# A change to a kernel

A Trainium2 kernel in Tile. Each change is traced through the code before it is run; then its result is given, and at the end why.

## The inputs

From the reference program:

~~~python
D_MODEL = 1024
BATCH = 1
SEQ = 512
DEPTH = 2
N_EVEN = (DEPTH + 1) // 2
N_ODD = DEPTH // 2
M_WIDTH = D_MODEL // 2
M_HEADS = 4
M_HEAD_DIM = M_WIDTH // M_HEADS
M_CONV = 4
QKV_BLOCK = 4
M_CHUNK = 64
S_WIDTH = D_MODEL // 2
S_GROUP = 16
S_GROUPS = S_WIDTH // S_GROUP
S_STATE = 64
DT_MIN = 1e-3
DT_MAX = 1e-1
IN_EVEN = 2 * M_WIDTH + S_WIDTH
MIX_EVEN = M_WIDTH + S_WIDTH
H_EXPAND = 128
H_HEADS = D_MODEL // H_EXPAND
H_WIDTH = H_HEADS * H_EXPAND
H_CHUNK = 64
IN_ODD = 4 * H_WIDTH
D_FF = -(-8 * D_MODEL // (3 * 256)) * 256
EPS = 1e-6
kernel_name = 'hybrid_mlstm_s5_hgrn2_trunk'
~~~

The reference program's inputs, by name, type and shape:

~~~text
x: float32 [1, 512, 1024]
norm_g: float32 [2, 4, 1024]
ab_w_in: float32 [1, 1024, 1536]
ab_conv_w: float32 [1, 4, 512]
ab_conv_b: float32 [1, 512]
ab_wq: float32 [1, 128, 4, 4]
ab_wk: float32 [1, 128, 4, 4]
ab_wv: float32 [1, 128, 4, 4]
ab_w_if: float32 [1, 1536, 8]
ab_b_if: float32 [1, 8]
ab_mh_gain: float32 [1, 512]
ab_skip: float32 [1, 512]
ab_a_re: float32 [1, 32, 64]
ab_a_im: float32 [1, 32, 64]
ab_log_dt: float32 [1, 32]
ab_b_re: float32 [1, 32, 64, 16]
ab_b_im: float32 [1, 32, 64, 16]
ab_c_re: float32 [1, 32, 16, 64]
ab_c_im: float32 [1, 32, 16, 64]
ab_d: float32 [1, 512]
ab_w_glu: float32 [1, 512, 512]
ab_b_glu: float32 [1, 512]
ab_w_out: float32 [1, 1024, 1024]
c_w_in: float32 [1, 1024, 4096]
c_lb_raw: float32 [2, 1024]
c_g_gain: float32 [1, 1024]
c_w_out: float32 [1, 1024, 1024]
ffn_w1: float32 [2, 1024, 2816]
ffn_w3: float32 [2, 1024, 2816]
ffn_w2: float32 [2, 2816, 1024]
~~~

## The kernel

This version passes the check below. Parts that the changes do not touch are left out, as marked.

~~~python
from contextlib import ExitStack
import numpy as np
import concourse.bacc as bacc
import concourse.bass as bass
import concourse.tile as tile
from concourse import mybir
from concourse.bass_utils import run_bass_kernel_spmd
F32 = mybir.dt.float32
F32R = mybir.dt.float32r
BF16 = mybir.dt.bfloat16
AF = mybir.ActivationFunctionType
ALU = mybir.AluOpType
PSUM = bass.MemoryType.PSUM
T = 512
D = 1024
KD = 8
EPS = 1e-6
WARM = 9
# ... lines 19 to 24 stand in the diff
ORDER = "f0 q0 f1 q1 v0 f2 q2 f3 q3 g0 g1 v1 f4 q4 f5 q5 g2 f6 q6 g3 f7 q7 g4 g5 g6 g7".split()
ENDS = (27, 95, 135)
ELSEWHERE = [i + j for i in ENDS for j in range(3)]
BANKS = {"mm": 4, "s": 2, "m": 2}
def table(**k):
    r, o = {}, 0
    for n, w in k.items():
# ... lines 32 to 37 left out
class Sched:
    def __init__(self, nc):
        self.nc = nc
        self.fr = dict(pe=0.0, v=0.0, a=0.0, g=0.0, d=0.0)
# ... lines 42 to 46 left out
        self.alone = False
    def spawn(self, gen, wake=0.0, prio=1):
        self.n += 1
        self.tasks.append([wake, prio, self.n, gen, None, None, 0.0])
    SLACK = 1.8
    def on(self, eng, t=0.0):
        return ["v" if eng == "tt" and self.alone else eng.replace("tt", "g"), t]
    def signal(self, key, t):
        self.ev[key] = t
    def run(self):
        while self.tasks:
            now = self.fr["pe"]
            best = None
            for t in self.tasks:
                if t[4] is not None:
# ... lines 62 to 65 left out
                w = max(t[0], t[6], 0.0 if t[5] is None else self.fr[t[5]] - self.SLACK)
                key = (max(w, now), t[1], w, t[2])
                if best is None or key < best[0]:
                    best = (key, t, w)
            if best is None:
                raise RuntimeError("tasks wait for " + str([t[4] for t in self.tasks]))
            t = best[1]
            self.fr["pe"], self.w = best[0][0], best[2]
            self.cur = t
# ... lines 75 to 94 left out
        self.fr[eng] = s + cost
# ... lines 96 to 103 left out
    def mm(self, out, lhsT, rhs, start=True, stop=True, after=0.0, beside=False):
        p = 4 if lhsT.dtype == F32 else 1
        n = 12 if beside else max(self._n(out), 32 * p)
        self.nc.tensor.matmul(out, lhsT=lhsT, rhs=rhs, start=start, stop=stop, skip_group_check=True)
        return self._go("pe", after, p * n / 2400.0 + 0.003)
    def tp(self, out, in_, ident, after=0.0):
        self.nc.tensor.transpose(out, in_, ident)
        return self._go("pe", after, 0.107)
    def act(self, out, in_, func=AF.Copy, scale=1.0, bias=0.0, after=0.0):
        x = (0 if isinstance(scale, float) else 0.093) + (0 if isinstance(bias, float) else 0.093)
        t = self.SETS.get(func, self.table)
        if t != self.table:
            self.table = t
            self.nc.scalar.preload_act_table_set(t)
            self.fr["a"] = max(self.fr["a"], self.w) + 1.29
        self.nc.scalar.activation(out=out, in_=in_, func=func, scale=scale, bias=bias)
        return self._go("a", after, self._n(out) / 1200.0 + 0.08 + x)
    def tt(self, out, in0, in1, op, after=0.0, eng="v"):
        n = self._n(out)
        if eng == "v" or self.alone and op != ALU.pow:
            self.nc.vector.tensor_tensor(out=out, in0=in0, in1=in1, op=op)
            return self._go("v", after, n / 960.0 + 0.07)
        self.nc.gpsimd.tensor_tensor(out=out, in0=in0, in1=in1, op=op)
        return self._go("g", after, n * (0.00176 if op == ALU.mult and len(in0.shape) > 2 else 0.0022) + (0.2 + 0.17 * n if op == ALU.pow else 0.1))
    def ts(self, out, in0, s1, op0, s2=None, op1=ALU.bypass, after=0.0, eng="v"):
        n = self._n(out)
        e = self.nc.vector if eng == "v" else self.nc.gpsimd
        e.tensor_scalar(out=out, in0=in0, scalar1=s1, scalar2=s2, op0=op0, op1=op1)
        return self._go(eng, after, n / 1530.0 + (0.065 if isinstance(s1, float) else 0.12) if eng == "v" else n * 0.00096 + 0.1)
    def stt(self, out, in0, scalar, in1, op0, op1, after=0.0):
        self.nc.vector.scalar_tensor_tensor(out=out, in0=in0, scalar=scalar, in1=in1, op0=op0, op1=op1)
        return self._go("v", after, self._n(out) / 960.0 + 0.13)
    def scan(self, out, d0, d1, op0, op1, after=0.0):
        self.nc.vector.tensor_tensor_scan(out, d0, d1, 0.0, op0, op1)
        return self._go("v", after, self._n(out) / 480.0 + 0.07)
    def zero(self, out, value=0.0):
        self.nc.gpsimd.memset(out, value)
        return self._go("g", 0.0, self._n(out) * 0.0009 + 0.05)
    def dma(self, out, in_, after=0.0, mb=0.0):
# ... lines 143 to 145 left out
class Weights:
# ... lines 147 to 150 left out
        self.S, self.pool, self.chunks = S, pool, chunks
        self.raw, self.t, self.place = {}, {}, {}
        self.used = 0
        self.bias = 0.5
    def load(self, i, after=0.0):
# ... lines 156 to 159 left out
        r = self.pool.tile([128, 1024], F32, name="wraw", tag="wraw", bufs=self.RB)
        ts = []
# ... lines 162 to 167 left out
    def task(self):
        S = self.S
        ring = []
        for i in range(len(self.chunks)):
# ... lines 172 to 190 left out
            r, n, ts = self.raw.pop(i)
            for j, (c, t) in enumerate(zip(self.pieces(i, n), ts)):
                if t > S.fr["pe"]:
                    yield t
                t1 = S.act(h[:, c], r[:, c], after=t)
# ... lines 196 to 212 left out
class Kernel:
    def __init__(self, ctx, tc, a, out):
        self.ctx, self.tc, self.nc, self.a, self.out = ctx, tc, tc.nc, a, out
        self.S = Sched(tc.nc)
        self.cst = ctx.enter_context(tc.tile_pool(name="cst", bufs=1))
        self.per = ctx.enter_context(tc.tile_pool(name="per", bufs=1))
        self.wp = ctx.enter_context(tc.tile_pool(name="wp", bufs=1))
        self.ps = ctx.enter_context(tc.tile_pool(name="ps", bufs=4, space=PSUM))
        self.nbank = dict.fromkeys(BANKS, 0)
        self.X = self.per.tile([128, KD, 516], F32, name="X")
        self.Y = self.per.tile([128, KD, T], F32, name="Y")
# ... lines 224 to 237 left out
    def alloc(self, tag):
        return (yield from self.allocs(tag, 1))[0]
    def allocs(self, tag, count):
        n0 = self.nbank[tag]
        self.nbank[tag] += count
        r = []
        for n in range(n0, n0 + count):
            if n >= BANKS[tag]:
                yield ("free", tag, n - BANKS[tag])
            r.append((self.ps.tile([128, 512], F32, name=f"b{tag}{n}", tag=tag, bufs=BANKS[tag]), ("free", tag, n)))
# ... lines 248 to 259 left out
    def pt(self, tag, shape=(128, 512), dt=F32, bufs=1):
        return self.per.tile(list(shape), dt, name=tag, tag=tag, bufs=bufs)
    def consts(self):
        S, nc, c = self.S, self.nc, self.cst
# ... lines 264 to 274 left out
        self.tx = [0.0] * KD
        t1 = S.dma(p1, a["p1"], mb=0.1)
        self.t1 = t1
# ... lines 278 to 280 left out
        def late():
# ... lines 282 to 285 left out
            t = S.dma(self.setb.rearrange("p (r x) -> p r x", r=2)[:, :, 0:512],
                      a["s5bc"].rearrange("p (r x) -> p r x", r=2), mb=0.52)
            S.signal("setb", t)
# ... lines 289 to 295 left out
        S.spawn(late(), prio=0)
        S.nc.scalar.preload_act_table_set(S.SETS[AF.Sin])
        S.table = S.SETS[AF.Sin]
        self.mean = c.tile([128, 1], F32, name="mean")
        self.one = c.tile([128, 1], F32, name="one")
        self.mhalf = c.tile([128, 4], F32, name="mhalf")
        z = self.pt("xl7")
        S.zero(z)
        ps = self.ps.tile([128, 512], F32, name="warm", tag="m", bufs=BANKS["m"])
        for _ in range(WARM):
            S.mm(ps, z[:, 0:128].bitcast(F32R), z.bitcast(F32R))
# ... lines 307 to 321 stand in the diff
        t = S.ts(r[:, :nt], ps[:, :nt], EPS, ALU.add, after=t)
        self.free(key)
        t = S.tt(q[:, :nt], r[:, :nt], self.mhalf[:, :nt], ALU.pow, after=t, eng="g")
        return q, t
    def rstd_rows(self, q, nt, tag, strided=False, after=0.0):
        S = self.S
        yield "p2"
        yield after
        ps, key = yield from self.alloc("m")
        for i in range(nt):
            t = S.mm(ps[:, 128 * i:128 * i + 128], q[:, i:i + 1].to_broadcast([128, 128]), self.ident, after=after)
        yield t
        if tag is None:
            return ps[:, :128 * nt], t
        rb = self.pt(tag) if isinstance(tag, str) else tag
        if strided:
            t = S.act(rb.rearrange("p (c s) -> p s c", s=nt), ps[:, :128 * nt].rearrange("p (s c) -> p s c", s=nt),
                      after=t)
        else:
            t = S.act(rb, ps[:, :128 * nt], after=t)
        self.free(key)
        return rb, t
    def prod(self, ps, chunk, xh, xl, ks, cols, first=True, last=True, kofs=0):
        S = self.S
# ... lines 346 to 348 left out
        for j, k in enumerate(ks):
# ... lines 350 to 353 left out
            S.mm(ps, h[:, w, :], xl[k][:, cols], start=False, stop=False)
            t = S.mm(ps, l[:, w, :], xh[k][:, cols], start=False, stop=z)
            yield t
    def full(self, xh, xl, nk, evac, need=None, k0=0):
        S = self.S
        i = self.W.take()
        yield ("w", i)
        ps, key = yield from self.alloc("mm")
        if need is None:
            for t in self.prod(ps, i, xh, xl, range(k0, k0 + nk), slice(0, T), kofs=k0):
                yield 0
        else:
            for k in range(nk):
                yield need[k]
                for t in self.prod(ps, i, xh, xl, [k0 + k], slice(0, T), first=k == 0, last=k == nk - 1, kofs=k0):
                    yield 0
        self.W.release(i)
        S.spawn(self.evac(evac(ps, slice(0, T), t), key), wake=t, prio=1.3)
    def start4(self, evacs, ready):
        S = self.S
# ... lines 374 to 393 left out
    def out_phase(self, xh, xl, nk, src, dst, gi=None, nxt=None, need=None, k0=0):
        S = self.S
# ... lines 396 to 406 left out
        acc, accs = None, []
        self.fin = [None] * KD
        def ev(ps, cols, t, m):
# ... lines 410 to 413 left out
            alone = m >= KD - (2 if nxt is None else 1) if hf else False
# ... lines 415 to 423 left out
            elif not alone:
                sq = self.pt(f"n{2 + m % 2}")
                t = S.act(sq[:, cols], self.y[m][:, cols], AF.Square, after=t)
                t = S.tt(acc[:, cols], acc[:, cols], sq[:, cols], ALU.add, after=t, eng="v" if m >= KD - 2 else "g")
            else:
                sq = self.rj if m == KD - 1 else self.pt("n4")
# ... lines 430 to 452 left out
    def junction(self, accs, cols, gi, nxt):
        S = self.S
# ... lines 455 to 457 left out
        rb, t = yield from self.rstd_rows(q, 2, self.rj[:, cols] if nxt or not hf else None, after=t)
# ... lines 459 to 470 left out
        for k in range(KD + 2):
            yield t
            if k < KD:
                if hf == 0:
                    self.xh[k] = self.pt(f"xh{k}", dt=F32R)
                    self.xl[k] = self.pt(f"xl{k}", dt=F32R)
                tmp = self.jt[k % 4 // 2][:, 256 * (k % 2):256 * (k % 2) + 256]
                tk[k] = S.stt(tmp, self.y[k][:, cols], self.ng[:, l, i, k:k + 1], rb, ALU.mult, ALU.mult, after=t)
            if 0 < k <= KD:
                j = k - 1
                xk = self.x[j][:, cols]
                tmp = self.jt[j % 4 // 2][:, 256 * (j % 2):256 * (j % 2) + 256]
                tk[j] = S.tt(xk, xk, tmp, ALU.add, after=tk[j])
# ... lines 484 to 486 left out
            t = max(t, S.fr["v"] - 0.6)
        S.signal(("half", gi), t)
        if hf == 1:
            S.spawn(self.prenorm(nxt), wake=max(S.fr["g"], S.fr["v"], self.tsq))
    def finish(self, rb, cols, t):
        S = self.S
        for k in range(0, KD, 2):
            tk = []
            for j in (k, k + 1):
                yield t
                xk, tmp = self.x[j][:, cols], self.fin[j][:, cols]
                tk.append((xk, tmp, S.tt(tmp, self.y[j][:, cols], rb, ALU.mult, after=t)))
            for (xk, tmp, t1), eng in zip(tk, "gg" if k == 2 else "gv"):
                t1 = S.tt(xk, xk, tmp, ALU.add, after=t1, eng=eng)
            S.dma(self.out[:, k:k + 2, cols], self.X[:, k:k + 2, cols], after=max(S.fr["g"], t1), mb=0.26)
            t = max(t, S.fr["v"] - 0.6)
    def operand(self, k, cols, nxt, tk):
        S = self.S
        xk = self.x[k][:, cols]
        h, l = self.xh[k][:, cols], self.xl[k][:, cols]
        g = self.ng[:, nxt[0], nxt[1], k:k + 1]
        t1 = S.act(h, xk, scale=g, after=tk)
        if k == 0:
            S.act(self.acc2[:, cols], xk, AF.Square, after=tk)
        else:
            sq = self.pt(f"n{2 + k % 2}")
            self.tsq = S.act(sq[:, cols], xk, AF.Square, after=tk)
            if k < KD - 1 or not cols.start:
                S.tt(self.acc2[:, cols], self.acc2[:, cols], sq[:, cols], ALU.add, after=self.tsq)
        def low():
            t2 = S.stt(l, xk, g, h.bitcast(F32), ALU.mult, ALU.subtract, after=t1)
            if k == KD - 1 and cols.start:
                self.tsq = S.tt(self.acc2[:, cols], self.acc2[:, cols], sq[:, cols], ALU.add, after=self.tsq)
            S.signal((nxt, k, cols.start // 256), t2)
        return low
    def startup(self, nxt):
# ... lines 523 to 529 stand in the diff
            h = self.xh[k] = self.pt(f"xh{k}", dt=F32R)
            l = self.xl[k] = self.pt(f"xl{k}", dt=F32R)
            t = S.act(h, self.x[k], scale=g, after=self.tx[k])
            yield t
            t = S.stt(l, self.x[k], g, h.bitcast(F32), ALU.mult, ALU.subtract, after=t)
            S.signal((nxt, k, 1), t)
            S.spawn(self.square(k, nxt), prio=1.05)
# ... lines 537 to 559 stand in the diff
        self.rb = rb
        S.signal(("rb", nxt), t)
    def ffn(self, l, nxt):
        S = self.S
        me = (l, 2)
        with_pool = self.tc.tile_pool(name=f"ffn{l}", bufs=1)
        fp = with_pool.__enter__()
# ... lines 567 to 570 left out
        def ev1(j):
            def f(ps, cols, t):
                yield ("rb", me)
                a1 = fp.tile([128, T], F32, name="a1", tag="a1", bufs=3)
                t = S.tt(a1, ps, self.rb, ALU.mult, after=t)
# ... lines 576 to 580 left out
        def ev3(j, pos):
            def f(ps, cols, t):
                yield ("rb", me)
                a3 = fp.tile([128, T], F32, name="a3", tag="a3", bufs=2)
                t = S.tt(a3, ps, self.rb, ALU.mult, after=t)
# ... lines 586 to 590 left out
                t1 = S.act(gh[j], a3, after=t)
                yield t1
                t = S.tt(gl[j], a3, gh[j].bitcast(F32), ALU.subtract, after=t1)
# ... lines 594 to 596 left out
        for p, nk in enumerate(PARTS):
# ... lines 598 to 600 left out
            if p == 0:
                yield from self.start4(todo[:4], me)
                todo = todo[4:]
            for e in todo:
                yield from self.full(self.xh, self.xl, KD, e)
# ... lines 606 to 610 left out
        S, c = self.S, self.cst
# ... lines 612 to 627 left out
    def mixer1(self, nxt):
        S = self.S
        me = (1, 0)
        pool = self.tc.tile_pool(name="mix1", bufs=1)
        fp = pool.__enter__()
# ... lines 633 to 672 left out
        def evg(h):
            def f(ps, cols, t):
# ... lines 675 to 689 left out
                t1 = S.act(oh[h], a, after=t)
# ... lines 691 to 700 left out
        def gates():
            for h in range(8):
# ... lines 703 to 712 left out
                t1 = S.act(d, a, AF.Ln, after=t)
# ... lines 714 to 741 left out
        def head(h, em, d, b, dec, t4, t6):
# ... lines 743 to 766 left out
            st = w2("st", 1, (128, 8, 128))
# ... lines 768 to 771 left out
            for c in (0, 1, 3, 5, 2, 4, 6):
                pp = slice(64 * (c % 2), 64 * (c % 2) + 64)
# ... lines 774 to 796 left out
            sq = self.pt("n6")
# ... lines 798 to 820 left out
        S.spawn(gates(), prio=1)
        S.spawn(heads(), prio=1)
        ev = dict(f=evf, q=evq, g=evg)
        for o in ORDER[4:]:
# ... lines 825 to 829 left out
            for j in range(4):
# ... lines 831 to 834 left out
                for kk, t_ in order if j < 3 else sorted(order, key=lambda o: o[1]):
                    k = 2 * j + kk
                    ps, key = bs[t_]
                    c = slice(128 * t_, 128 * t_ + 128)
                    S.mm(ps, self.xh[k][:, c], wh[:, 512 * kk:512 * kk + 512], start=k == 0, stop=False, after=tw)
                    S.mm(ps, self.xh[k][:, c], wl[:, 512 * kk:512 * kk + 512], start=False, stop=False)
                    t = S.mm(ps, self.xl[k][:, c], wh[:, 512 * kk:512 * kk + 512], start=False, stop=k == KD - 1)
                    yield 0
                    if k == KD - 1:
                        S.spawn(self.evac(evv(t_, n)(ps, None, t), key), wake=t)
                self.W.release(i)
        def put():
            yield ("hd", 7)
            for j, tags in enumerate((("v0", "v1"), ("v2", "v3"), ("st", "xw"))):
                self.W.put(ENDS[2] + j, fp, tags, D)
        S.spawn(put())
        yield from self.out_phase(oh, ol, KD, None, None, (1, 1), nxt, need=[("out1", h) for h in range(8)])
        pool.__exit__(None, None, None)
    def angle(self, r, th, k):
        S = self.S
        S.ts(k, th, 1.0 / TWO_PI, ALU.mult, MAGIC, ALU.add)
        S.ts(k, k, MAGIC, ALU.subtract)
        S.stt(r, k, -C1, th, ALU.mult, ALU.add)
        S.stt(r, k, -C2, r, ALU.mult, ALU.add)
        S.stt(r, k, -C3, r, ALU.mult, ALU.add)
    def sincos(self, sn, cs, r, k, outs=None):
        S = self.S
        S.ts(r, r, 6.28, ALU.min, -6.28, ALU.max)
        t = S.act(k, r, AF.Sin, scale=0.5, after=S.fr["v"])
        t = S.act(sn, r, AF.Sin, scale=0.25, after=t)
        yield t
        S.stt(cs, k, -2.0, k, ALU.mult, ALU.mult, after=t)
        S.stt(sn, sn, -2.0, sn, ALU.mult, ALU.mult)
        S.ts(sn, sn, 2.0, ALU.mult, 2.0, ALU.add)
        for so, co, e in outs or [(sn, cs, None)]:
            c = (slice(None),) * 2 + (e,) if outs else slice(None)
            S.ts(co, cs[c], 1.0, ALU.add)
            S.tt(so, sn[c], k[c], ALU.mult)
    def s5_setup(self, fp):
        S, nc = self.S, self.nc
        w = lambda n, sh: fp.tile(list(sh), F32, name=n)
        tmp = [fp.tile([128, 512], F32, name=f"set{i}", tag=f"t{i}") for i in (2, 3, 4)]
        par = self.p1("s5").rearrange("p (i g) -> p i g", i=3)
        bri = self.setb[:, 0:512].rearrange("p (r g e) -> p r g e", r=2, g=16)
# ... lines 879 to 887 stand in the diff
        sm = w("s5sm", (128, 14, 16))
        dt, th, mag, r, k, sn, cs, ar, ai, x1, x2, gr, gi, rho = [sm[:, i, :] for i in range(14)]
        are, aim = par[:, 0], par[:, 1]
        nc.vector.memset(k, float(np.float32(np.e)))
        def exp(o, x):
            t = S.tt(o, k, x, ALU.pow, after=max(td, S.fr["v"]), eng="g")
            S.ts(x2, x, float(1.0 - np.float32(np.e) / np.e), ALU.mult, 1.0, ALU.add)
# ... lines 895 to 913 stand in the diff
        yield from exp(mag, x1)
        yield S.on("v")
        self.angle(r, th, ar)
        yield S.on("v")
        yield from self.sincos(sn, cs, r, k)
        yield S.on("v")
# ... lines 920 to 923 left out
        S.tt(ar, mag, cs, ALU.mult)
        S.tt(ai, mag, sn, ALU.mult)
        yield S.on("v")
        S.ts(x1, ar, -1.0, ALU.add)
        S.tt(gi, ai, are, ALU.mult)
        S.tt(gr, x1, are, ALU.mult)
        S.tt(x1, x1, aim, ALU.mult)
        S.tt(cs, ai, aim, ALU.mult)
        yield S.on("v")
        S.tt(gi, gi, x1, ALU.subtract)
# ... lines 934 to 941 stand in the diff
        S.ts(k, r, 12288.0, ALU.add)
        S.ts(k, k, 12288.0, ALU.subtract)
        S.tt(x1, r, k, ALU.subtract)
        ei = self.sel[:, 32:56].unsqueeze(1).broadcast_to([128, 16, 24])
        b24 = lambda z: z.unsqueeze(2).broadcast_to([128, 16, 24])
        yield S.on("v")
        S.tt(q24, b24(k), ei, ALU.mult)
        S.ts(k24, q24, 1.0 / TWO_PI, ALU.mult, MAGIC, ALU.add)
        yield S.on("v")
        S.ts(k24, k24, MAGIC, ALU.subtract)
        S.stt(r24, k24, -C1, q24, ALU.mult, ALU.add)
        yield S.on("v")
        S.tt(q24, b24(x1), ei, ALU.mult)
        S.stt(r24, k24, -C2, r24, ALU.mult, ALU.add)
# ... lines 956 to 972 stand in the diff
        g1 = gr.unsqueeze(2).broadcast_to([128, 16, 16])
        g2 = gi.unsqueeze(2).broadcast_to([128, 16, 16])
        S.tt(A1, g1, bri[:, 0], ALU.mult)
        S.tt(B1, g2, bri[:, 1], ALU.mult)
        yield S.on("v")
        S.tt(A2, g1, bri[:, 1], ALU.mult)
        S.tt(B2, g2, bri[:, 0], ALU.mult)
        yield S.on("v")
# ... lines 981 to 988 stand in the diff
            p, q = pc[:, :, :, (e - 1) // 2], pc[:, :, :, e // 2]
            S.tt(x1, p[:, 0], q[:, 0], ALU.mult)
            S.tt(x2, p[:, 1], q[:, 1], ALU.mult)
            S.tt(cs, p[:, 0], q[:, 1], ALU.mult)
            yield S.on("v")
            S.tt(dt, p[:, 1], q[:, 0], ALU.mult)
            S.tt(pc[:, 0, :, e], x1, x2, ALU.subtract)
            t = S.tt(pc[:, 1, :, e], cs, dt, ALU.add)
            S.act(pb[:, :, :, 3 - e], pc[:, :, :, e - 1], after=t)
        S.tt(rho, mag, mag, ALU.mult)
# ... lines 999 to 1021 stand in the diff
        kd = self.tts[:, 1024:1536].rearrange("p (g u q) -> p g u q", g=16, u=2)
        ci = [cri[:, 0].rearrange("p g e -> p (g e)"), nci]
        S.ts(nci, cri[:, 1].rearrange("p g e -> p (g e)"), -1.0, ALU.mult)
        self.WB = [[None] * 4, [None] * 4]
        def turn(q, t):
            yield "p2"
            for i in range(2):
                wb = fp.tile([128, 4, 128], F32, name=f"WB{i}{q}", tag=f"S{1 + i}{q}")
                self.WB[i][q] = wb
                ps, key = yield from self.alloc("s")
                for p in range(4):
                    tp = S.tp(ps[:, 128 * p:128 * p + 128], m1[i][q][:, p, :], self.ident, after=t)
                yield tp
                S.act(wb, ps.rearrange("p (g x) -> p g x", x=128), after=tp)
                self.free(key)
            S.signal(("WB", q), S.fr["a"] + 0.2)
            ps, key = yield from self.alloc("s")
            for p in range(4):
                c = slice(64 * q + 32 * (p // 2), 64 * q + 32 * (p // 2) + 32)
                o = ps[32 * p:32 * p + 32, 0:128]
                S.mm(o, ci[0][:, c], m1[0][q][:, p, :], start=True, stop=False, beside=p > 0)
                tp = S.mm(o, ci[1][:, c], m1[1][q][:, p, :], start=False, stop=True, beside=p > 0)
            nonlocal nt
            nt += 1
            if nt == 4:
                S.signal("m1", tp)
            yield tp
# ... lines 1049 to 1075 stand in the diff
            yield ("kk", q)
        ps, key = yield from self.alloc("s")
        for g in range(4):
            c = slice(128 * g, 128 * g + 128)
            t = S.tp(ps[:, c], kk[:, c], self.ident)
        yield t
        k4 = kd.rearrange("p (a b) u q -> p a b u q", b=2)
        for b in range(2):
            src = ps.rearrange("p (a z) -> p a z", z=64)[:, :, 48 * b:48 * b + 16]
            t = S.tt(k4[:, :, b], src.unsqueeze(2).broadcast_to([128, 8, 2, 16]),
                     self.sel[:, 56:58].unsqueeze(1).unsqueeze(3).broadcast_to([128, 8, 2, 16]), ALU.mult, after=t)
# ... lines 1087 to 1089 left out
        q = slice(96, 128)
        S.tt(kx[q], self.ident[q, 96:128].unsqueeze(1).broadcast_to([32, 16, 32]),
             self.p2("dd")[q].unsqueeze(2).broadcast_to([32, 16, 32]), ALU.mult)
        t = S.tt(kf[q], kf[q], kx[q], ALU.add)
        yield "tz"
# ... lines 1095 to 1099 left out
        S.signal("TT", S.fr["a"])
    def s5_main(self, fp):
        S = self.S
# ... lines 1103 to 1106 left out
        for j in range(4):
            u = self.X[:, j, 0:T]
            ps, key = yield from self.alloc("s")
            for p in range(4):
                c = slice(128 * p, 128 * p + 128)
                t = S.tp(ps[:, c], u[:, c], self.ident)
# ... lines 1113 to 1115 left out
        S.signal("ud", S.fr["pe"])
        v3 = lambda x: x.rearrange("p (g c) -> p g c", g=4)
        for j in range(4):
            yield ("WB", j)
            yield ("cs", j)
            t1, t2, t3, t4 = [fp.tile([128, T], F32, name=f"t{i}", tag=f"t{i}") for i in range(1, 5)]
            co, si = self.cs[j]
            pv = yield from self.allocs("s", 2)
            for i in range(2):
                for p in range(4):
                    c = slice(128 * p, 128 * p + 128)
                    t = S.mm(pv[i][0][:, c], self.WB[i][j][:, p, :], U[j][:, c])
# ... lines 1128 to 1130 left out
            S.tt(t1, vr, co, ALU.mult, after=t)
            yield S.on("v")
            S.tt(t4, vr, si, ALU.mult)
            self.free(kr)
            yield S.on("v")
            S.tt(t3, vi, co, ALU.mult)
            yield S.on("v")
            t = S.tt(t2, vi, si, ALU.mult)
# ... lines 1139 to 1142 left out
            tb_ = S.tt(t3, t3, t4, ALU.subtract, after=t, eng="g")
            for z in (xr, xi):
                S.zero(v3(z)[:, :, 0:1])
            yield S.on("v")
            S.tt(t1, t1, t2, ALU.add)
            yield S.on("v")
            rho = lambda p: self.rho[:, 4 * j + p:4 * j + p + 1].broadcast_to([128, 128])
            for p in range(4):
                c = slice(128 * p, 128 * p + 128)
                t = S.scan(t1[:, c], rho(p), t1[:, c], ALU.mult, ALU.add)
            t = S.tt(t4, t1, si, ALU.mult, after=t, eng="g")
            yield S.on("v", tb_)
            for p in range(4):
                c = slice(128 * p, 128 * p + 128)
                S.scan(t3[:, c], rho(p), t3[:, c], ALU.mult, ALU.add, after=tb_)
            S.tt(t2, t3, si, ALU.mult)
            yield S.on("v", t)
            S.tt(t1, t1, co, ALU.mult)
            yield S.on("v")
            S.tt(t3, t3, co, ALU.mult)
            yield S.on("v")
            a = slice(0, 127)
            b = slice(1, 128)
            ti = S.tt(v3(xi)[:, :, b], v3(t4)[:, :, a], v3(t3)[:, :, a], ALU.add)
            yield S.on("v")
            t = S.tt(v3(xr)[:, :, b], v3(t1)[:, :, a], v3(t2)[:, :, a], ALU.subtract)
            S.signal(("cd", j), max(t, ti))
            S.spawn(self.s5_out(fp, j, xr, xi), wake=max(t, ti), prio=1.1)
            yield t
# ... lines 1172 to 1193 stand in the diff
    def s5_out(self, fp, j, xr, xi):
        S = self.S
        U = self.U
        yield "TT"
        yield ("WC", j)
        ps, key = yield from self.alloc("mm")
        for p in range(4):
            c = slice(128 * p, 128 * p + 128)
            S.mm(ps[:, c], U[j][:, c], self.TT[:, 4 * j + p, :], start=True, stop=False)
            S.mm(ps[:, c], xr[:, c], self.WC[0][j][:, p, :], start=False, stop=False)
            t = S.mm(ps[:, c], xi[:, c], self.WC[1][j][:, p, :], start=False, stop=True)
# ... lines 1205 to 1209 left out
        ps, key = yield from self.alloc("mm")
        for i in range(4):
            c = slice(128 * i, 128 * i + 128)
            t = S.tp(ps[:, c], U[j][:, c], self.ident)
# ... lines 1214 to 1221 left out
        t = S.tt(self.yl[j], U[j], self.yh[j].bitcast(F32), ALU.subtract, after=t1_)
        S.signal(("yl", j), t)
    def ml_setup(self, fp):
        S, nc = self.S, self.nc
        wq = self.p2("wqkv").rearrange("p (i j e) -> p i j e", i=3, j=4)
        wt = self.p2("wqkt").rearrange("p (i j e) -> p i j e", i=2, j=4)
        self.cv = self.p2("conv").rearrange("p (j i) -> p j i", j=4)
        self.hv = self.p2("hv").rearrange("p (i j) -> p i j", i=3)
        self.bif = self.p2("bif")
# ... lines 1231 to 1241 stand in the diff
        self.bd = []
        tb = 0.0
        for i, tag in enumerate(("n2", "n3", "n6")):
            b = self.pt(tag)
            self.bd.append(b)
            yield S.on("tt")
            t = S.tt(b.rearrange("p (j n e) -> p j n e", j=4, n=32),
                     (wq if i == 2 else wt)[:, i].unsqueeze(2).broadcast_to([128, 4, 32, 4]),
                     self.sel[:, 0:32].unsqueeze(1).unsqueeze(3).broadcast_to([128, 4, 32, 4]), ALU.mult, eng="g")
            tb = t if i == 1 else tb
        yield S.on("tt")
        t = S.tt(wif, wif, wq.rearrange("p i j e -> p (i j) e").unsqueeze(3).broadcast_to([128, 12, 4, 8]), ALU.mult,
                 eng="g")
        yield S.on("tt")
        S.tt(wif[:, :, 0:2, :], wif[:, :, 0:2, :], wif[:, :, 2:4, :], ALU.add, eng="g")
        t = S.tt(wif[:, :, 0, :], wif[:, :, 0, :], wif[:, :, 1, :], ALU.add, eng="g")
        yield S.on("v", t)
        S.stt(wif[:, 0:4, 0, :], wif[:, 4:8, 0, :], 128.0 ** -0.5, wif[:, 0:4, 0, :], ALU.mult, ALU.add, after=t)
        for z, i in ((0, 0), (1, 8)):
            S.act(self.wg[:, z, :, 0:8], wif[:, i:i + 4, 0, :], after=S.fr["v"])
        S.ts(self.negm, self.tri, 1e30, ALU.mult, -1e30, ALU.add)
        S.act(self.idb, self.ident)
        S.signal("ml", S.fr["a"])
        yield tb
        ps, key = yield from self.alloc("m")
        for j in range(4):
            c = slice(128 * j, 128 * j + 128)
            t = S.mm(ps[:, c], self.bd[0][:, c], self.bd[1][:, c])
        yield S.on("a", t)
        t = S.act(self.bd[0], ps, scale=128.0 ** -0.5, after=t)
        self.free(key)
        S.signal("bd", t)
    def conv(self, j, t):
        S = self.S
        x, y = self.Y[:, j], self.xc[:, j]
        w = lambda i: self.cv[:, j, i:i + 1]
        yield S.on("a", t)
        yield S.act(y, x, AF.Identity, scale=w(3), bias=w(4), after=t)
        for i in (2, 1, 0):
            sh = 3 - i
            yield S.on("v")
            t = S.stt(y[:, sh:], x[:, :T - sh], w(i), y[:, sh:], ALU.mult, ALU.add)
        yield S.on("a", t)
        t = S.act(y, y, AF.Silu, after=t)
        S.signal(("xc", j), t)
    def mlstm(self, fp):
        S, nc = self.S, self.nc
        self.mxh = None
# ... lines 1290 to 1302 stand in the diff
                S.act(qT[j], ps, after=t)
                self.free(key)
            S.signal("qd", t)
        def values():
            yield "ud"
            for j in range(4):
                yield ("xm", j)
            for i in range(4):
                S.zero(v1[i][:, :, 128:129], 1.0)
                ps, key = yield from self.alloc("m")
# ... lines 1313 to 1318 left out
        G = fp.tile([128, T], F32, name="G", tag="e1", bufs=2)
        K2 = fp.tile([128, T], F32, name="K2", tag="e1", bufs=2)
        RR = self.pt("n1")
        for z in (G, RR):
            S.zero(z)
        S.zero(G[32:36], 1.0)
        S.zero(RR[0:4], 1.0)
        S.spawn(values(), prio=0.8)
        S.spawn(queries(), prio=1.15)
# ... lines 1328 to 1330 left out
        pg, kg = yield from self.alloc("mm")
# ... lines 1332 to 1334 left out
        for j in range(4):
            yield ("xc", j)
        for j in range(4):
            t = S.mm(pg[32 * j:32 * j + 32], self.wg[:, 0, j], xc[:, j], start=False, stop=True, beside=j > 0)
# ... lines 1339 to 1343 left out
        pg, kg = yield from self.alloc("m")
        t = S.mm(pg[0:36], self.p2("gsel"), K2, after=t)
        yield S.on("a", t)
        t = S.act(lf, pg[32:36], AF.Identity, bias=self.bif[32:36], after=t)
        t0 = S.act(li, pg[0:4], AF.Identity, bias=self.bif[0:4])
        self.free(kg)
        yield S.on("a", t0)
        S.act(b, lf, AF.Abs, after=t)
# ... lines 1352 to 1354 left out
        S.stt(lf, lf, 0.0, b, ALU.min, ALU.subtract, after=t)
# ... lines 1356 to 1366 left out
        t1 = t
# ... lines 1368 to 1376 left out
        one = lambda h: self.sel[:, 62 + h:63 + h].broadcast_to([128, 128])
# ... lines 1378 to 1398 left out
        S.spawn(head(0), prio=1.2)
        S.spawn(head(1), prio=1.2)
        yield t
        ps, key = yield from self.alloc("m")
# ... lines 1403 to 1464 left out
    def post(self, fp, i, pn, po, gate, t, to):
        S, nc = self.S, self.nc
# ... lines 1467 to 1479 left out
        st = fp.tile([128, 7, 4], F32, name="mst", tag="mst", bufs=4)
# ... lines 1481 to 1506 left out
        ps, key = yield from self.alloc("mm")
# ... lines 1508 to 1530 left out
        t1 = S.act(self.mxh[:, :, tok[i]], o, after=t)
# ... lines 1532 to 1534 left out
    def skip(self):
        S = self.S
        yield "kw"
        for j in range(4):
            yield ("P", j)
            yield S.on("a")
            S.act(self.xc[:, j], self.xc[:, j], scale=self.hv[:, 1, j:j + 1])
        S.signal("sk", S.fr["a"])
    def mixer0(self, nxt):
        S, nc = self.S, self.nc
        me = (0, 0)
        pool = self.tc.tile_pool(name="mix0", bufs=1)
        fp = pool.__enter__()
        self.setb = fp.tile([128, 1536], F32, name="setb")
        self.xc = fp.tile([128, 4, T], F32, name="xc")
        self.tts = fp.tile([128, 2048], F32, name="tts", tag="kT")
        for tag in ("S6", "S6", "tp", "t1", "t2", "t3", "t4", "e1", "e1") + tuple(
                f"S{i}{q}" for i in (1, 2) for q in range(4)):
            fp.tile([128, 2 * T if tag == "S6" else T], F32, name=tag, tag=tag, bufs=2 if tag in ("S6", "e1") else 1)
        self.consts()
        S.spawn(self.startup(me), prio=0)
        S.spawn(self.W.task(), prio=0.5)
        S.spawn(self.s5_setup(fp), prio=1.05)
        S.spawn(self.ml_setup(fp), prio=0.85)
        S.spawn(self.s5_main(fp), prio=1)
        S.spawn(self.mlstm(fp), prio=1.05)
        S.spawn(self.skip(), prio=1.1)
        def evu(s, ps, t):
            yield ("rc", me)
            yield S.on("a")
            for j in range(4):
                u = self.X[:, j, 0:T].rearrange("p (g s e) -> p g s e", g=4, s=4)
                t = S.act(u[:, :, s, :], ps[:, 128 * j:128 * j + 128].rearrange("p (g e) -> p g e", g=4),
                          scale=self.rc[:, s:s + 1], after=t)
# ... lines 1569 to 1571 left out
        for j in range(4):
            i = self.W.take()
            for kk in range(2):
# ... lines 1575 to 1577 left out
                yield (me, k, 1)
                xs = [x[k].rearrange("p (c s) -> p s c", s=4) for x in (self.xh, self.xl)]
                for s in range(4):
                    ps, key = bs[s]
                    S.mm(ps, xs[0][:, s], wh[:, 512 * kk:512 * kk + 512], start=k == 0, stop=False, after=tw)
                    S.mm(ps, xs[0][:, s], wl[:, 512 * kk:512 * kk + 512], start=False, stop=False)
                    t = S.mm(ps, xs[1][:, s], wh[:, 512 * kk:512 * kk + 512], start=False, stop=k == KD - 1)
                    if k == KD - 1:
                        S.spawn(self.evac(evu(s, ps, t), key), wake=t, prio=0.6)
                    yield 0
# ... lines 1588 to 1594 stand in the diff
                S.signal(("xm", j), t)
                S.spawn(self.conv(j, t), wake=t, prio=0.75)
            return f
        def evz(j):
            def f(ps, cols, t):
                yield "vd"
                yield "gx"
                yield ("xc", j)
                yield S.on("v", t)
                t = S.tt(self.Y[:, j], ps, self.rb, ALU.mult, after=t)
                yield "read"
                yield S.on("a", t)
                t = S.act(self.Y[:, j], self.Y[:, j], AF.Silu, after=t)
                S.signal(("zs", j), t)
            return f
        for j in range(4):
            yield from self.full(self.xh, self.xl, KD, evm(j))
            self.W.bias = 3.0
        for j in range(4):
            yield from self.full(self.xh, self.xl, KD, evz(j))
        S.signal("zmd", S.fr["pe"])
        osh, osl = [None] * 4, [None] * 4
        def evo(m):
            def f(ps, cols, t):
# ... lines 1619 to 1621 left out
                t = S.act(sg, ps, AF.Sigmoid, bias=self.hv[:, 2, m:m + 1], after=t)
# ... lines 1623 to 1628 left out
                t1 = S.act(osh[m], sg, after=t)
                yield S.on("v", t1)
                t = S.tt(osl[m], sg, osh[m].bitcast(F32), ALU.subtract, after=t1)
                S.signal(("os", m), t)
            return f
        for g in range(2):
            i = self.W.take()
            yield ("w", i)
            for mm in range(2):
                for k in range(4):
                    yield ("yl", k)
                ps, key = yield from self.alloc("mm")
                for k in range(4):
                    for t in self.prod(ps, i, self.yh, self.yl, [k], slice(0, T), first=k == 0, last=k == 3,
# ... lines 1643 to 1654 left out
        self.W.bias = 0.0
# ... lines 1656 to 1659 left out
        yield from self.out_phase(osh, osl, 4, None, part, need=[("os", k) for k in range(4)])
        for i in range(4):
            yield ("om", i)
        S.spawn(tail(), prio=0)
# ... lines 1664 to 1690 left out
    at = dict(q=0, f=8, g=24)
# ... lines 1692 to 1744 left out
        S = K.S
# ... lines 1746 to 1758 left out
    I = {k: np.asarray(v) for k, v in inputs.items()}
# ... lines 1760 to 1768 left out
~~~

## The check

Each version is built for the chip and then run in the instruction-level simulator with its race detector on. The run must end, and the outputs must be finite and agree with the reference within bounds. A version can fail by a data race, a semaphore race, a deadlock, NaN or inf, wrong values, a read of memory that it has not written, or a refusal by the build. The simulator fills memory that was never written with NaN and refuses most reads of bytes that still belong to an earlier tile. Tile gives a tile its slot at its first write; tiles of one tag take their slots in the order in which the code first writes them, while other ready work may be reordered; a deadlock over slots is found when the kernel is built. The race detector takes semaphore waits and drains, with what follows from them, as order. Queue order serves between TensorE's matmuls and transposes, except in the row-tile case below; on another engine it does not order a compute instruction's write after an earlier compute instruction's read, whatever the distance. It also counts as data races, when nothing orders them, two engines on one PSUM bank and 32-partition quadrant, reads included; two matmuls from different row tiles of one tiling mode into one bank and quadrant; and two Pool instructions in which different Q7 cores both read or both write the same 16 partitions, the cores being counted from each operand's start partition. A wait on an engine's compute instruction covers its earlier compute instructions. Most reads of SBUF or PSUM bytes last written under another tensor's name are refused, padding included.

## Change 1, to the kernel above

~~~diff
--- before.py
+++ after.py
@@ -19,6 +19,7 @@
 PARTS = (6, 8, 8)
 TWO_PI = 6.283185307179586
 MAGIC = 12582912.0
+PI = 3.14159250
 C1 = 6.28125
 C2 = 0.0019350051879882812
 C3 = TWO_PI - C1 - C2
@@ -307,15 +308,18 @@
         S.zero(self.mean, 1.0 / D)
         S.zero(self.one, 1.0)
         S.zero(self.mhalf, -0.5)
-    def rstd_cols(self, accs, nt, strided=False, after=0.0):
+    def rstd_cols(self, accs, nt, after=0.0):
         S = self.S
         yield after
-        ps, key = yield from self.alloc("m")
-        v = [a.rearrange("p (c s) -> p s c" if strided else "p (s c) -> p s c", s=nt) for a in accs]
-        for j in range(len(v)):
-            for i in range(nt):
-                t = S.mm(ps[:, i:i + 1], v[j][:, i, :], self.mean, start=i + j == 0, stop=j == len(v) - 1,
-                         after=after if j == len(v) - 1 else 0.0)
+        if accs is None:
+            (ps, key), t = self.sums, after
+        else:
+            ps, key = yield from self.alloc("m")
+            v = [a.rearrange("p (s c) -> p s c", s=nt) for a in accs]
+            for j in range(len(v)):
+                for i in range(nt):
+                    t = S.mm(ps[:, i:i + 1], v[j][:, i, :], self.mean, start=i + j == 0, stop=j == len(v) - 1,
+                             after=after if j == len(v) - 1 else 0.0)
         yield t
         r = self.pt("rstat", (128, 4), bufs=2)
         q = self.pt("rcol", (128, 4), bufs=3)
@@ -523,7 +527,6 @@
         S = self.S
         self.xh = [None] * KD
         self.xl = [None] * KD
-        self.acc2 = self.pt("n1")
         for k in range(KD):
             yield ("x", k)
             g = self.ng[:, nxt[0], nxt[1], k:k + 1]
@@ -537,23 +540,22 @@
     def square(self, k, nxt):
         S = self.S
         if k == 0:
-            t = S.act(self.acc2, self.x[k], AF.Square)
+            self.sums = yield from self.alloc("m")
         else:
-            if k > 2:
-                yield ("sq", k - 2)
-            sq = self.pt(f"n{2 + k % 2}")
-            t = S.act(sq, self.x[k], AF.Square)
             yield ("sq", k - 1)
-            yield t
-            pool = k < KD - 2 and max(S.fr["g"], S.fr["pe"]) + 1.2 < max(S.fr["v"], S.fr["pe"]) + 0.6
-            t = S.tt(self.acc2, self.acc2, sq, ALU.add, after=t, eng="g" if pool else "v")
+        sq = self.Y[:, k]
+        t = S.act(sq, self.x[k], AF.Square)
+        yield t
+        v = sq.rearrange("p (c s) -> p s c", s=4)
+        for i in range(4):
+            t = S.mm(self.sums[0][:, i:i + 1], v[:, i, :], self.mean, start=i + k == 0, stop=k == KD - 1, after=t)
         S.signal(("sq", k), t)
         if k == KD - 1:
             S.spawn(self.prenorm(nxt), wake=t, prio=0)
     def prenorm(self, nxt):
         S = self.S
         st = nxt == (0, 0)
-        q, t = yield from self.rstd_cols([self.acc2], 4, strided=st, after=S.cur[0])
+        q, t = yield from self.rstd_cols(None if st else [self.acc2], 4, after=S.cur[0])
         self.rc = q
         S.signal(("rc", nxt), t)
         rb, t = yield from self.rstd_rows(q, 4, "n4", strided=st, after=t)
@@ -879,9 +881,9 @@
         cri = self.setb[:, 768:1280].rearrange("p (r g e) -> p r g e", r=2, g=16)
         pb = self.setb[:, 1280:1408].rearrange("p (r g s) -> p r g s", r=2, g=16)
         pc = self.setb[:, 1408:1536].rearrange("p (r g s) -> p r g s", r=2, g=16)
-        m1 = [[self.Y[:, 4 * i + q].rearrange("p (g x) -> p g x", g=4) for q in range(4)] for i in range(2)]
         self.WC = [[fp.tile([128, 4, 128], F32, name=f"WC{i}{q}", tag=f"S{3 + i}{q}") for q in range(4)]
                    for i in range(2)]
+        m1 = self.WC
         self.TT = fp.tile([128, 16, 128], F32, name="TT", tag="S5")
         td = self.t1
         yield td
@@ -895,19 +897,14 @@
             yield t
             S.tt(o, o, x2, ALU.mult, after=t)
         def zeros():
-            for i in range(2):
-                for q in range(4):
+            for q in range(4):
+                for i in range(2):
                     yield S.on("g")
                     S.zero(self.WC[i][q])
+                S.signal(("z", q), S.fr["g"])
             yield S.on("g")
             S.zero(self.TT)
             S.signal("tz", S.fr["g"])
-        def zeros1():
-            for q in range(4):
-                for i in range(2):
-                    yield S.on("g")
-                    S.zero(self.Y[:, 4 * i + q])
-                S.signal(("z", q), S.fr["g"])
         yield from exp(dt, par[:, 2])
         S.tt(x1, are, dt, ALU.mult)
         S.tt(th, aim, dt, ALU.mult)
@@ -934,8 +931,9 @@
         S.tt(gr, gr, cs, ALU.add)
         S.tt(gi, gi, x2, ALU.mult)
         S.tt(gr, gr, x2, ALU.mult)
-        oab = [self.pt("n0"), self.pt("n5")]
-        q24, k24, r24, c24 = [z[:, 0:384].rearrange("p (g e) -> p g e", g=16) for z in tmp + oab[:1]]
+        self.ra = self.tts[:, 1792:1920].rearrange("p (g e) -> p g e", g=16)
+        self.rbb = self.setb[:, 512:768].rearrange("p (g e) -> p g e", g=16)
+        q24, k24, r24 = [z[:, 0:384].rearrange("p (g e) -> p g e", g=16) for z in tmp]
         S.ts(th, r, 4.0, ALU.mult)
         self.angle(r, th, k)
         yield S.on("v")
@@ -956,17 +954,13 @@
         yield S.on("v")
         S.stt(r24, k24, -C3, r24, ALU.mult, ALU.add)
         S.tt(r24, r24, q24, ALU.add)
-        yield "setb"
-        yield S.on("v")
-        self.tba = self.setb[:, 512:768].rearrange("p (z g e) -> p z g e", z=2, g=16)
-        tbb = [z.rearrange("p (z g e) -> p z g e", z=2, g=16) for z in (self.xc[:, 3], self.setb[:, 0:512])]
-        self.tbb = tbb[0]
-        yield from self.sincos(q24, c24, r24, k24, [(z[:, 1], z[:, 0], e) for z, e in
-                                                    ((self.tba, slice(0, 8)), (self.tbb, slice(8, 24)))])
+        yield S.on("v")
+        for z, e in ((self.ra, slice(0, 8)), (self.rbb, slice(8, 24))):
+            S.ts(z, r24[:, :, e], PI, ALU.min, -PI, ALU.max)
         self.cs = {}
         S.spawn(self.rotations(fp), wake=S.fr["v"], prio=1)
-        S.spawn(zeros1(), prio=0.6)
-        S.spawn(zeros(), prio=1)
+        S.spawn(zeros(), prio=0.6)
+        yield "setb"
         yield S.on("v")
         A1, B1, A2, B2 = [tmp[i // 2][:, 256 * (i % 2):256 * (i % 2) + 256].rearrange("p (g e) -> p g e", g=16)
                           for i in range(4)]
@@ -981,8 +975,6 @@
         S.tt(bri[:, 0], A1, B1, ALU.subtract)
         S.tt(bri[:, 1], A2, B2, ALU.add)
         yield S.on("v")
-        nc.vector.memset(pb[:, 0, :, 3], 1.0)
-        nc.vector.memset(pb[:, 1, :, 3], 0.0)
         S.ts(pc[:, 0, :, 0], ar, 0.0, ALU.add)
         S.ts(pc[:, 1, :, 0], ai, 0.0, ALU.add)
         for e in range(1, 4):
@@ -999,23 +991,25 @@
         S.tt(rho, rho, rho, ALU.mult)
         self.rho = rho
         yield max(S.fr["v"], S.fr["a"] + 0.2)
-        def outer(dst, q, p, ip, m, im, op):
-            g = slice(4 * q, 4 * q + 4)
-            pp = lambda i: p[:, i, g].unsqueeze(3).broadcast_to([128, 4, 4, 16])
-            mm = lambda i: m[:, i, g].unsqueeze(2).broadcast_to([128, 4, 4, 16])
+        oab = [self.pt("n5"), self.pt("n0"), self.tts[:, 1024:1536]]
+        def outer(w, z, ns, p, ip, m, im, op):
+            g = slice(8 * z, 8 * z + 8)
+            pp = lambda i: p[:, i, g, 0:ns].unsqueeze(3).broadcast_to([128, 8, ns, 16])
+            mm = lambda i: m[:, i, g].unsqueeze(2).broadcast_to([128, 8, ns, 16])
             nonlocal no
-            A4, B4 = [z[:, 256 * (no % 2):256 * (no % 2) + 256].rearrange("p (g s e) -> p g s e", g=4, s=4) for z in oab]
-            no += 1
-            pool = not S.alone and S.fr["g"] < max(S.fr["v"], S.fr["pe"]) + 0.3
-            t = S.tt(B4, pp(ip[1]), mm(im[1]), ALU.mult, eng="g" if pool else "v")
+            A4, B4 = [o[:, 0:128 * ns].rearrange("p (g s e) -> p g s e", g=8, s=ns) for o in (oab[1 + no], oab[0])]
+            no = 1 - no
+            S.tt(B4, pp(ip[1]), mm(im[1]), ALU.mult)
+            yield S.on("v")
             S.tt(A4, pp(ip[0]), mm(im[0]), ALU.mult)
-            yield S.on("v", t if pool else 0.0)
-            d = dst.rearrange("p g (s u e) -> p g s u e", s=4, u=2)
-            t = S.tt(A4, A4, B4, op, after=t)
-            yield S.on("a", t)
-            for u in range(2):
-                h = slice(64 * u, 64 * u + 64)
-                t = S.act(d[h, :, :, u, :], A4[h], after=t)
+            yield S.on("v")
+            t = S.tt(A4, A4, B4, op)
+            for y in range(2):
+                d = w[2 * z + y].rearrange("p g (s u e) -> p g s u e", s=4, u=2)
+                yield S.on("a", t)
+                for u in range(2):
+                    h = slice(64 * u, 64 * u + 64)
+                    t = S.act(d[h, :, 0:ns, u, :], A4[h, 4 * y:4 * y + 4], after=t)
             return t
         no = nt = 0
         kk, kx, nci = self.tts[:, 0:512], self.tts[:, 512:1024], self.tts[:, 512:768]
@@ -1049,27 +1043,32 @@
             t = S.act(kk[:, 128 * q:128 * q + 128], ps[:, 0:128], after=tp)
             self.free(key)
             S.signal(("kk", q), t)
-        for q in range(4):
-            yield ("z", q)
-            yield from outer(m1[0][q], q, pb, (0, 1), bri, (0, 1), ALU.subtract)
-            t = yield from outer(m1[1][q], q, pb, (0, 1), bri, (1, 0), ALU.add)
-            if q == 3:
-                S.act(tbb[1], tbb[0], after=t)
-                self.tbb = tbb[1]
-            S.spawn(turn(q, t), wake=t, prio=2)
+        for z in range(2):
+            yield ("z", 2 * z + 1)
+            for i in range(2):
+                for q in (2 * z, 2 * z + 1):
+                    d = m1[i][q].rearrange("p g (s u e) -> p g s u e", s=4, u=2)
+                    for u in range(2):
+                        h = slice(64 * u, 64 * u + 64)
+                        S.act(d[h, :, 3, u, :], bri[h, i, 4 * q:4 * q + 4])
+            yield from outer(m1[0], z, 3, pb, (0, 1), bri, (0, 1), ALU.subtract)
+            t = yield from outer(m1[1], z, 3, pb, (0, 1), bri, (1, 0), ALU.add)
+            for q in (2 * z, 2 * z + 1):
+                S.spawn(turn(q, t), wake=t, prio=2)
             yield S.on("v")
         yield "m1"
         S.cur[1] = 0.95
         S.spawn(self.toeplitz(kk, kx, kd), prio=0.9)
-        yield "tz"
-        for q in range(4):
+        oab[2] = self.setb[:, 0:512]
+        for z in range(2):
             yield S.on("v")
-            yield from outer(self.WC[0][q], q, pc, (0, 1), cri, (0, 1), ALU.subtract)
+            yield from outer(self.WC[0], z, 4, pc, (0, 1), cri, (0, 1), ALU.subtract)
         S.ts(pc, pc, -1.0, ALU.mult)
-        for q in range(4):
+        for z in range(2):
             yield S.on("v")
-            t = yield from outer(self.WC[1][q], q, pc, (0, 1), cri, (1, 0), ALU.add)
-            S.signal(("WC", q), t)
+            t = yield from outer(self.WC[1], z, 4, pc, (0, 1), cri, (1, 0), ALU.add)
+            for q in (2 * z, 2 * z + 1):
+                S.signal(("WC", q), t)
     def toeplitz(self, kk, kx, kd):
         S = self.S
         for q in range(4):
@@ -1172,22 +1171,25 @@
     def rotations(self, fp):
         S = self.S
         v4 = lambda x: x.rearrange("p (g a b) -> p g a b", g=4, a=8)
+        yield ("rc", (0, 0))
         for j in range(4):
-            if j > 1:
-                yield ("cd", j - 2)
-            cs = fp.tile([128, 2, T], F32, name="csq", tag="S6", bufs=2)
-            t1 = fp.tile([128, T], F32, name="tp", tag="tp")
+            cs = fp.tile([128, 2, T], F32, name="csq", tag="S6", bufs=2) if j < 2 else self.Y[:, 2 * j:2 * j + 2]
+            k = fp.tile([128, T], F32, name="tp", tag="tp")
             co, si = cs[:, 0], cs[:, 1]
             g4 = slice(4 * j, 4 * j + 4)
-            A = lambda z: self.tba[:, z, g4].unsqueeze(3).broadcast_to([128, 4, 8, 16])
-            B = lambda z: self.tbb[:, z, g4].unsqueeze(2).broadcast_to([128, 4, 8, 16])
-            for o, m, p, q in ((si, ALU.add, 1, 0), (co, ALU.subtract, 0, 1)):
-                yield S.on("tt")
-                S.tt(v4(o), A(0), B(p), ALU.mult, eng="g")
-                yield S.on("tt")
-                S.tt(v4(t1), A(1), B(q), ALU.mult, eng="g")
-                yield S.on("tt")
-                t = S.tt(o, o, t1, m, eng="g")
+            yield S.on("v")
+            t = S.tt(v4(si), self.ra[:, g4].unsqueeze(3).broadcast_to([128, 4, 8, 16]),
+                     self.rbb[:, g4].unsqueeze(2).broadcast_to([128, 4, 8, 16]), ALU.add)
+            yield S.on("a", t)
+            S.act(k, si, AF.Sin, scale=-0.5, after=t)
+            t = S.act(co, si, AF.Sin, scale=0.25, after=t)
+            yield S.on("a", t)
+            t = S.act(si, co, AF.Square, scale=2.0)
+            S.act(co, k, AF.Square)
+            yield S.on("v", t)
+            t = S.stt(si, si, 2.0, k, ALU.subtract, ALU.mult, after=t)
+            yield S.on("a")
+            t = max(t, S.act(co, co, AF.Identity, scale=-2.0, bias=self.one))
             self.cs[j] = co, si
             S.signal(("cs", j), t)
             yield t
@@ -1231,11 +1233,10 @@
         self.wg = self.tts[:, 1536:1792].rearrange("p (z j g) -> p z j g", z=2, j=4)
         self.negm = fp.tile([128, 128], BF16, name="negm")
         self.idb = fp.tile([128, 128], BF16, name="idb")
-        yield ("rb", (0, 0))
+        yield ("rc", (0, 0))
         wif = self.pt("n1")[:, 0:384]
         t = S.dma(wif, self.a["wif"], mb=0.2)
         wif = wif.rearrange("p (j e o) -> p j e o", j=12, e=4)
-        yield ("WB", 0)
         yield "p2"
         yield t
         S.zero(self.wg)
@@ -1290,13 +1291,15 @@
         yield "ml"
         xc = self.xc
         xm = [self.Y[:, j] for j in range(4)]
-        qT = [self.Y[:, 4 + j] for j in range(4)]
+        qT = []
         tok = [slice(128 * i, 128 * i + 128) for i in range(4)]
         v1 = [self.X[:, i, :].rearrange("p (h e) -> p h e", h=4) for i in range(4)]
         def queries():
             yield "bd"
+            yield "zmd"
             for j in range(4):
                 yield ("xc", j)
+                qT.append(self.pt(f"xl{j}"))
                 ps, key = yield from self.alloc("m")
                 t = S.mm(ps, self.bd[0][:, tok[j]], xc[:, j])
                 yield S.on("a", t)
@@ -1588,7 +1591,7 @@
             self.W.release(i)
         def evm(j):
             def f(ps, cols, t):
-                yield "m1"
+                yield ("rb", me)
                 yield S.on("v", t)
                 t = S.tt(self.Y[:, j], ps, self.rb, ALU.mult, after=t)
                 yield "read"
~~~

### Trace

**Step 1. Hunks in order.**
- `PI = 3.14159250` is added.
- `rstd_cols`: with `accs is None` it takes a ready bank `self.sums` (tag "m").
- `startup`/`square`: `acc2` in tag n1 goes. Squares go to `Y[:, k]`, and TensorE sums them into one "m" bank.
- `s5_setup`: `m1 = self.WC`; one `zeros` task; `ra` in tts 1792:1920, `rbb` in setb 512:768, both clamped angles; `oab` becomes n5, n0 and a tts slice.
- `outer` works on 8 groups, with `ns` powers.
- `rotations`: Sin per element; cs for j = 2, 3 lives in `Y[:, 4:8]`.
- `ml_setup` waits for "rc", no longer for "rb" and ("WB", 0).
- `queries`: qT moves to tags xl0..xl3 after "zmd".
- `evm` waits for ("rb", me) in place of "m1".

**Step 2. The PSUM sums.** `start=i + k == 0` is true only for k=0, i=0. Does that spoil columns 1 to 3? The Trainium skill (PSUM page) says the first flag clears the bits of the whole bank over the written quadrants, and that later unflagged matmuls overwrite where the bit is clear. So k=0, i=1..3 overwrite, k=1 adds, and k=7 ends with `stop`. The wait on `("sq", k - 1)` keeps k=0 first. Each output is [128,1] over all four quadrants, with lhsT a stride-4 view, as the old strided form had. `ts` reads the bank after the last matmul and `self.free(key)` uses the key from `self.sums`. Closed.

**Step 3. Banks of tag "m".** There are two. Warm occupies one physically and sums takes the other. `rstd_rows` allocates after `self.free(key)` has been reached, and `bd` comes after "rc". No holder waits for a second "m" bank here.

**Step 4. Y.** Squares fill Y[0..7] and are read by matmuls. `evm` writes Y[0..3] after "rb", which follows the sums. `rotations` writes Y[4:6] and Y[6:8] after "rc". These accesses are traced in that order, so they are ordered. `out_phase` may write y[m], but its operands wait for ("os", k), hence for the yl values, hence for every s5_main read of cs. The qT that lived in Y[4..7] has moved. Closed by `need=[("os", k) ...]`.

**Step 5. m1 shares WC.** Zeroes come first: `("z", 2 * z + 1)` means tiles 0..2z+1 of both i are cleared. Phase one writes blocks 0:3 through `outer` and block 3 through the copy from bri. `turn` reads them, and "m1" is signalled when nt reaches 4. Phase two writes `0:ns` with ns=4, the same diagonal blocks, so the zero remainder survives. "tz" is still signalled, which serves `toeplitz`; its removal from the WC loop is covered by the "z" waits.

**Step 6. Powers and shapes.** pb column 3 was (1, 0). Then m1[0] = bri0 and m1[1] = bri1, which is what `bri[h, i, 4 * q:4 * q + 4]` copies as [64,4,16] into `d[h, :, 3, u, :]`. For e=1,2,3 the code fills pb columns 2,1,0, so `0:3` reads only written columns. In `outer`, z=0 has g 0:8; y=0 sends A4[0:4] to w[0], y=1 sends A4[4:8] to w[1]. For z=1 the targets are w[2] and w[3]. Sizes are 384 and 512 columns, within 512. `no` runs 0,1,0,1, so oab[1] and oab[2] alternate.

**Step 7. Reused regions.** oab[2] is first tts 1024:1536, which is kd; `toeplitz` is spawned only after those four calls. It then becomes setb 0:512, which is bri, whose last readers are in phase one. kk, nci and wg lie elsewhere, and ra at 1792:1920 follows wg's 1792 end. rbb at 512:768 is not touched by the DMA, which fills 0:512 and 768:1280. Closed. How far n0 and n5 are used by mlstm stands in omitted lines.

**Step 8. qT and waits.** "zmd" follows the issue of all z matmuls, the last shown readers of xl. Its four "mm" banks are released once "vd", "gx" and ("xc", j) come. `values` waits on "ud", xm and, in each round, an "m" bank. Where "gx" is signalled, and where heads index `qT`, is omitted. Nothing printed makes "gx" wait for "qd". The wif tile in n1 no longer follows an acc2 there, so it has no earlier holder to wait for.

**Step 9. Rotation identities.** With θ = ra + rbb: k = sin(−θ/2), co = sin(θ/4), si = 4 sin²(θ/4). Then (si − 2)·k = 2cos(θ/2)·sin(θ/2) = sin θ. co = 1 − 2 sin²(θ/2) = cos θ. Each overwrite of si and co follows its reads in the trace. The largest Sin argument is 0.5·2·3.1415925, within π. The bias `self.one` is written in `consts`. Shapes [128,4,8,16] agree.

**Step 10. Does the clamp change the angle?** `k` is r rounded to 2^-10 through 12288, so |x1| ≤ 2^-11. r24 is k·ei reduced to ±π, then plus x1·ei. If ei reaches 112 (8 steps of 16, as `v4` suggests), r24 may pass π by up to 0.055. The old bound, 6.28, never bit. `S.ts(z, r24[:, :, e], PI, ALU.min, -PI, ALU.max)` now cuts such entries, a real phase error. With evenly spread angles about 0.2% of the 16384 ra entries would be cut. Each concerns one state of 64 for 16 chunk positions. The relative error in the scan part would then be near 7e-4, less in the trunk's output, which has other terms. Whether the bounds notice is not printed; the hi/lo products hint at tight bounds, so this is open.

**Step 11. Weighing.** No race, unwritten read or illegal operand follows from the printed lines. The riskiest new access is m1 sharing WC, closed by `yield "m1"` before the second `outer` phase. The clamp in step 10 is the leading possible fault and would show as wrong values; slot order among omitted mlstm tags is second. The clamp's error is small and sparse, so a pass is somewhat more likely.

Verdict before the run: it passes the check (chance of passing: 64 in 100).

### Result

The version passed the check.

## Why change 1 passed

A near version deadlocked:

~~~text
DeadlockException: Deadlock detected!
Tile wraw_1032 (needed by I-1033, InstDMACopy from kernel.py::144) is waiting for a slot of tag 'wraw' (without tag= or offset=, a tile's tag is its name) of pool 'wp' (bufs=2); all of that tag's slots are held by wraw_768, wraw_852.
Tile t1_810 (needed by I-891, InstTensorTensor from kernel.py::125) is waiting for a slot of tag 't1' (without tag= or offset=, a tile's tag is its name) of pool 'mix0' (bufs=1); all of that tag's slots are held by set1_476.
Tile xr1_1121 (needed by I-1173, InstMemset from kernel.py::141) is waiting for a slot of tag 'S11' of pool 'mix0' (bufs=1); all of that tag's slots are held by WB01_733.
[cut]
~~~

From that version to this one:

~~~diff
--- before.py
+++ after.py
@@ -992,5 +992,5 @@
         self.rho = rho
         yield max(S.fr["v"], S.fr["a"] + 0.2)
-        oab = [self.pt("n0"), self.pt("n5")] + [fp.tile([128, 512], F32, name=f"set{i}", tag=f"t{i}") for i in (1, 2)]
+        oab = [self.pt("n5"), self.pt("n0"), self.tts[:, 1024:1536]]
         def outer(w, z, ns, p, ip, m, im, op):
             g = slice(8 * z, 8 * z + 8)
@@ -998,5 +998,5 @@
             mm = lambda i: m[:, i, g].unsqueeze(2).broadcast_to([128, 8, ns, 16])
             nonlocal no
-            A4, B4 = [o[:, 0:128 * ns].rearrange("p (g s e) -> p g s e", g=8, s=ns) for o in oab[2 * no:2 * no + 2]]
+            A4, B4 = [o[:, 0:128 * ns].rearrange("p (g s e) -> p g s e", g=8, s=ns) for o in (oab[1 + no], oab[0])]
             no = 1 - no
             S.tt(B4, pp(ip[1]), mm(im[1]), ALU.mult)
@@ -1060,4 +1060,5 @@
         S.cur[1] = 0.95
         S.spawn(self.toeplitz(kk, kx, kd), prio=0.9)
+        oab[2] = self.setb[:, 0:512]
         for z in range(2):
             yield S.on("v")
~~~

The easiest break is scratch for `outer`. It runs in two phases, with the second held behind `yield "m1"` until all four `turn` tasks have read m1, which is WC. Meanwhile each round of the second loop of `s5_main` waits for `yield ("WB", j)`, `yield ("cs", j)` and two "s" banks, not for `outer`, so it can start j = 0 before `outer` is finished.

Here `oab = [self.pt("n5"), self.pt("n0"), self.tts[:, 1024:1536]]` takes nothing from t1 to t4. The older `tmp` tiles in t2, t3, t4 end with A1 to B2 or earlier, before `outer`.

The near version put `set1` in t1 and used it at every second call, into phase two. Its message says t1_810, needed by I-891, waits for a slot held by set1_476. Tile's rule that a tile gets its slot at first write, with `bufs=1`, decides it. The way back is likely this: I-891 is `S.tt(t1, vr, co, ALU.mult, after=t)`, and phase two's last VectorE uses of set1, which the ScalarE copies out of it wait for, stand behind it on VectorE, whose order `tc.manual_schedule()` fixes. The WB01_733 and wraw lines fit as consequences.

The slice brings one duty: `toeplitz` writes kd into it, so `oab[2] = self.setb[:, 0:512]` moves phase two to bri, whose readers are done.

On a chip. No chip run of this version is shown, and a pass in the simulator leaves that open.

The trace in hindsight. The forecast was right. Steps 5 and 7 carry it: m1 sharing WC, then kd and bri free when `oab[2]` uses them. The trace checked whose bytes `oab` reuses, but not that it stays out of tags t1 to t4, which `s5_main` claims before phase two; so the slot side was left unclosed. The pass settles step 10's doubt: the clamp's error stays within the check's bounds. Its ei limit of 112 and its 7e-4 are estimates, since the contents of `sel` are not printed. Step 7 on n0 and n5 and step 8 on "gx" and the heads rested on left-out lines; the pass settles both for the simulator.

To carry over. When scratch is moved or kept across a wait, check whether another task first writes a tile of that tag before the scratch's last use, and whether that last use depends on the task. If both hold, with the dependence on that first write or on work behind it, and the tag has one slot, Tile reports a deadlock when the kernel is built.
